# Modulated transformer layer with gated recurrence, dilated attention and convolutional feed-forward

A Trainium2 kernel in raw Bass, and a series of changes to it. Each change is traced through the code, then its result is given.

The kernel streams the weights as numbered units. SP loads each one into a raw buffer, the scalar engine copies it into a float32r high part `whi`, and pool writes the remainder into `wlo` (VectorE does so for unit 0). The tensor engine multiplies high and low parts in three passes into eight PSUM banks, which VectorE and the scalar engine evacuate. A start phase driven by the tuple `START` computes the modulation from the `ada` tiles, normalises `x` and builds `h` while units 0 and 1 grow their products tile by tile. Buffers are placed at fixed addresses, and some share bytes at different times. Order between engines comes from explicit semaphores such as `raw_in`, `hi_done`, `lo_done`, `part_done` and one full/free pair per bank.

## The inputs

The reference program's inputs, by name, type and shape:

~~~text
x: float32 [1, 512, 1024]
c: float32 [1, 1024]
w_ada: float32 [1, 1024, 6144]
b_ada: float32 [1, 6144]
g_norm_mix: float32 [1, 1024]
w_in: float32 [1, 1024, 8704]
lb_logits: float32 [2, 512]
g_hg_norm: float32 [1, 4, 128]
w_branch_a: float32 [1, 512, 1024]
w_branch_b: float32 [1, 512, 1024]
w_out: float32 [1, 1024, 1024]
g_norm_ffn: float32 [1, 1024]
w_up: float32 [1, 1024, 5632]
conv_w: float32 [1, 3, 2816]
conv_b: float32 [1, 2816]
w_down: float32 [1, 2816, 1024]
g_final: float32 [1024]
~~~

## The kernel

This version passes the check below. Parts that the changes do not touch are left out, as marked.

~~~python
from contextlib import ExitStack
import numpy as np
import concourse.bass as bass
from concourse import mybir
F32 = mybir.dt.float32
F32R = mybir.dt.float32r
I8 = mybir.dt.int8
ALU = mybir.AluOpType
ACT = mybir.ActivationFunctionType
AX_X = mybir.AxisListType.X
P = 128
D = 1024
S = 512
KT = D // P
TT = S // P
HEADS = 4
E_DIM = 128
CHUNK = 64
NCHUNK = S // CHUNK
HW = HEADS * 128
GROUPS = ((128, 1), (512, 4), (2048, 16))
NG = len(GROUPS)
ORDER = tuple(min(d, 4) for _, d in GROUPS)
D_FF = 2816
FT = D_FF // P
EPS = 1e-6
SCALE = float(E_DIM) ** -0.5
FAR = 1e36
KB = 1024
PAIRS = 2 * NG
U_HQ, U_HF, U_HI = 0, 2, 4
U_PAIR = 6
U_HG = U_PAIR + 3 * PAIRS
U_GA = U_HG + 2
U_GB = U_GA + 4
U_A = U_GB + 4
U_B = U_A + 2
U_OUT = U_B + 2
U_UP = U_OUT + 4
U_DOWN = U_UP + FT
N_UNITS = U_DOWN + FT // 2
C_HG, C_AQ = 3 * HW, 4 * HW
C_AK, C_AV = C_AQ + NG * HW, C_AQ + 2 * NG * HW
C_GATES = C_AQ + 3 * NG * HW
LEVELS = 6
SLOT_DIAG = 4
SLOT_LEVEL = 6
SLOT_KDT, SLOT_UPD, SLOT_O, SLOT_SS = 12, 13, 15, 16
SLOT_STAT = U_PAIR + 3 * PAIRS + 2
SLOT_BC = SLOT_STAT + 3
SLOT_ROW = U_A
MOD_FIRST = 8
MOD_KTS = 5
START = (("ada", 0), ("x", 0), ("ada", 4), ("xn", 0), ("unit", 0), ("ada", 1), ("h", 0), ("ada", 5), ("unit", 1),
         ("ada", 2), ("h", 1), ("ada", 6), ("ada", 3), ("h", 2), ("ada", 7), ("h", 3), ("unit", 2))
MOD_SLOT, MOD_TWICE = 17, (19, 20, 22, 23, 26)
MOD_UNITS = {}
for _u in range(MOD_SLOT, MOD_SLOT + 11):
    _n = MOD_FIRST + sum(len(v) for v in MOD_UNITS.values())
    MOD_UNITS[_u] = tuple(range(_n, _n + (2 if _u in MOD_TWICE else 1)))
START_ADA = [n for step, n in START if step == "ada"]
def pair(p):
    g = p // 2
    return g, 2 * (p % 2), ORDER[g]
def score_banks(p):
    return 2 if p // 2 == 0 else 1
def plan_banks():
    uses, table, turn = [0] * 8, {}, {"gemm": 0, "small": 0, "start": 0, "fourth": 0}
    def use(name, pool):
        banks = {"gemm": (0, 1, 2), "small": (3, 4, 5, 6, 7), "start": (3, 4, 5, 6), "fourth": (7,)}[pool]
        b = banks[turn[pool] % len(banks)]
        turn[pool] += 1
        table[name] = (b, uses[b])
        uses[b] += 1
# ... lines 75 to 99 left out
def tiles_of(u):
    if U_HI <= u < U_PAIR or (U_PAIR <= u < U_HG and (u - U_PAIR) % 3 == 2) or U_A <= u < U_UP:
        return 4
    return 2
def small_products(u):
# ... lines 105 to 135 left out
    if u in MOD_UNITS:
        names.append(("mod2", u))
    return names
BANKS = plan_banks()
BLOCKS0 = [(0, 0), (1, 0), (1, 1), (2, 1), (2, 2), (3, 2), (3, 3)]
BLOCKS1 = [(i, i) for i in range(TT)]
def blocks_of(p):
    return BLOCKS0 if p // 2 == 0 else BLOCKS1
def block_bank(p, n):
    if p // 2 == 0:
        return (0, n * P) if n < 3 else (1, (n - 3) * P)
    return 0, n * P
def layer_kernel(nc, x, c, w_ada, b_ada, g_norm_mix, w_in, lb_logits, g_hg_norm, w_branch_a, w_branch_b, w_out,
                 g_norm_ffn, w_up, conv_w, conv_b, w_down, g_final, out):
    with ExitStack() as ctx:
        BASE = 16512
        def at(name, kb, shape, dt=F32):
            return nc.alloc_sbuf_tensor_at(name, shape, dt, offset=BASE + int(kb * KB))
        raw = [at(f"w_raw{i}", 120 + 8 * i, [P, 2048]) for i in range(2)]
        whi = [at(f"w_hi{i}", 136 + 8 * i, [P, 2048], F32R) for i in range(2)]
        wlo = [at(f"w_lo{i}", 152 + 8 * i, [P, 2048], F32R) for i in range(2)]
        whi.append(at("w_hi_2", 64, [P, 2048], F32R))
        wlo.append(at("w_lo_2", 72, [P, 2048], F32R))
        h_hi = at("h_hi", 168, [P, KT, S], F32R)
        h_lo = at("h_lo", 184, [P, KT, S], F32R)
        x_in = at("x_in", 0, [P, TT, D])
        xn_in = at("xn_in", 16, [P, TT, D])
        ada = [at(f"ada{i}", 32 + 8 * i, [P, KT, 256]) for i in range(MOD_FIRST)]
        part = at("part", 96, [P, 4, 256])
        h_tmp = at("h_tmp", 100, [P, 4, S])
        hq = at("hq", 0, [P, HEADS, S])
        hk = at("hk", 8, [P, HEADS, S])
        hp = at("hp", 16, [P, HEADS, S])
        hv = at("hv", 24, [P, TT, HW])
# ... lines 170 to 216 left out
        def small(name, cols, rows=P, dt=F32):
            nonlocal off
            t = at(name, off, [rows, cols], dt)
            off += -(-cols * 4 // 32) * 32 / KB
            return t
# ... lines 222 to 248 left out
        mhalf = small("mhalf", 4)
        pick = small("pick", HEADS, HEADS, F32R)
        inv = at("inv", 62, [HEADS, S])
        assert BASE + off * KB <= nc.sbuf_usable_end, off
        B_ADA, G_MIX, G_FFN, G_HG, LB, C_ = 0, 48, 56, 64, 68, 76
        bank = [ctx.enter_context(nc.psum_tensor(f"bank{i}", [P, 512], F32)) for i in range(8)]
        def sem(name):
            return ctx.enter_context(nc.semaphore(name))
        full = [sem(f"bank_full{b}") for b in range(8)]
        free = [sem(f"bank_free{b}") for b in range(8)]
        raw_in = [sem(f"raw_in{i}") for i in range(2)]
        hi_done = sem("hi_done")
        lo_done = sem("lo_done")
        down_used = sem("down_used")
        x_in_s = [sem(f"x_landed{t}") for t in range(TT)]
        x_again = sem("x_again")
        vec_in = sem("vec_in")
        ada_in = [sem(f"ada_in{i}") for i in range(MOD_FIRST)]
        ada2_in = [sem(f"ada2_in{i}") for i in range(2)]
        part_done = sem("part_done")
        scaled_done = sem("scaled_done")
        rest_done = sem("rest_done")
        mod1_done = sem("mod1_done")
        part_chain = [sem("part_chain0"), sem("part_chain1")]
        gf_in = sem("gf_in")
# ... lines 274 to 305 left out
        def claim(eng, name):
            b, n = BANKS[name]
            if n:
                eng.wait_ge(free[b], n)
            return bank[b]
        def filled(ins, name):
            ins.then_inc(full[BANKS[name][0]], 1)
        def ready(eng, name):
            b, n = BANKS[name]
            eng.wait_ge(full[b], n + 1)
            return bank[b]
        def release(ins, name):
            ins.then_inc(free[BANKS[name][0]], 1)
        def evacuated(eng, name):
            b, n = BANKS[name]
            eng.wait_ge(free[b], n + 1)
        def scaled_before(n):
            return START_ADA.index(n) * (KT - MOD_KTS)
        def h_part(which, k):
            return h_tmp[:, k % 4, :] if which == 0 else h_tmp2[k // 2 % 2][:, k % 2, :]
        def cols_of(w, c0):
            return w[0][:, bass.ds(c0, 256)].rearrange("(k p) c -> p k c", p=P)
        def unit_source(u):
            if u < U_PAIR:
                return cols_of(w_in, 256 * u)
            if u < U_HG:
                p, what = divmod(u - U_PAIR, 3)
                return cols_of(w_in, (C_AQ, C_AK, C_AV)[what] + 256 * p)
            if u < U_GA:
                return cols_of(w_in, C_HG + 256 * (u - U_HG))
            if u < U_A:
                return cols_of(w_in, C_GATES + 256 * (u - U_GA))
            if u < U_OUT:
                w, j = (w_branch_a, u - U_A) if u < U_B else (w_branch_b, u - U_B)
                return w[0][:, 512 * j:512 * j + 512].rearrange("(k p) c -> p k c", p=P)
            return cols_of(w_out, 256 * (u - U_OUT))
# ... lines 342 to 345 left out
        def _(sp):
            def rows(dst, r0, src, n):
                sp.dma_start(dst[r0:r0 + n, :], src).then_inc(vec_in, 16)
            rows(vec_rows, C_, c.rearrange("b (k p) -> (b k) p", p=P), 8)
            rows(vec_rows, B_ADA, b_ada.rearrange("l (k p) -> (l k) p", p=P), 48)
            rows(vec_rows, G_MIX, g_norm_mix.rearrange("l (k p) -> (l k) p", p=P), 8)
            rows(vec_rows, G_FFN, g_norm_ffn.rearrange("l (k p) -> (l k) p", p=P), 8)
            rows(vec_rows, G_HG, g_hg_norm.rearrange("l h p -> (l h) p"), 4)
            rows(vec_rows, LB, lb_logits.rearrange("l (k p) -> (l k) p", p=P), 8)
            rows(conv_rows, 0, conv_w.rearrange("l j (k p) -> (l j k) p", p=P), 66)
            rows(conv_rows, 66, conv_b.rearrange("l (k p) -> (l k) p", p=P), 22)
            def load_unit(u, src, slot):
                if not isinstance(u, int) or u >= 2:
                    sp.wait_ge(hi_done, u - 1)
                    sp.wait_ge(lo_done, u - 1)
                width = src.shape[2]
                sp.dma_start(raw[slot][:, :].rearrange("p (k c) -> p k c", c=width), src).then_inc(raw_in[slot], 16)
            for step, n in START:
                if step == "x":
                    for t in range(TT):
                        sp.dma_start(x_in[:, t, :], x_tok[:, t, :]).then_inc(x_in_s[t], 16)
                if step == "ada":
                    sp.dma_start(ada[n][:, :, :], cols_of(w_ada, 256 * n)).then_inc(ada_in[n], 16)
                if step == "unit":
                    load_unit(n, unit_source(n), n % 2)
            for u in range(U_UP):
                if u == U_B + 2:
                    ready(sp, ("g", U_B - 1, 3))
                    sp.wait_ge(yblo_done, HEADS)
                    sp.dma_start(x1[:, :, :], x_tok).then_inc(x_again, 16)
                    sp.dma_start(gf_row[:, :], g_final.rearrange("(a d) -> a d", a=1).broadcast_to([P, D])).then_inc(gf_in, 16)
                if u >= 3:
                    load_unit(u, unit_source(u), u % 2)
                if u == MOD_SLOT:
                    ready(sp, ("o", HEADS - 1))
                for n in MOD_UNITS.get(u, ()):
                    if n >= MOD_FIRST + 2:
                        sp.wait_ge(part_done, n - 1)
                    sp.dma_start(ada2[n % 2][:, :, :], cols_of(w_ada, 256 * n)).then_inc(ada2_in[n % 2], 16)
            with sp.Fori(0, FT // 2) as i:
                load_unit(2 * i + U_UP, cols_of(w_up, i * 256), 0)
                load_unit(2 * i + U_UP + 1, cols_of(w_up, i * 256 + D_FF), 1)
            def down_rows(i):
                return w_down[0][bass.ds(i * 256, 256), :].rearrange("(k p) c -> p k c", p=P)
            with sp.Fori(0, FT // 4) as i:
                load_unit(2 * i + U_DOWN, down_rows(2 * i), 0)
                load_unit(2 * i + U_DOWN + 1, down_rows(2 * i + 1), 1)
            load_unit(N_UNITS - 1, down_rows(FT // 2 - 1), 0)
            pieces = [(t, slice(0, D)) for t in range(TT - 1)] + [(TT - 1, slice(512 * i, 512 * i + 512)) for i in range(2)]
            for i, (t, cols) in enumerate(pieces):
                if t < TT - 2:
                    sp.wait_ge(y_done, t + 1)
                else:
                    sp.wait_ge(y_last[i - (TT - 2)], 1)
                sp.dma_start(out_tok[:, t, cols], x1[:, t, cols]).then_inc(out_done, 16)
            sp.wait_ge(out_done, 16 * (TT + 1))
        @block.gpsimd
        def _(pool):
            n_chain = [0]
            def link(ins):
                n_chain[0] += 1
                ins.then_inc(pchain, 1)
                pool.wait_ge(pchain, n_chain[0])
            def select(t, pattern, base, mult, op=ALU.is_ge, fill=0.0):
                link(pool.affine_select(out=t, in_=t, compare_op=op, fill=fill, base=base, pattern=pattern,
                                        channel_multiplier=mult))
# ... lines 412 to 416 left out
            def inverse_root(first, n):
                cols = slice(first, first + n)
                link(pool.tensor_scalar(rstd[:, cols], ssq[:, cols], 1.0 / D, EPS, ALU.mult, ALU.add))
                pool.tensor_tensor(rstd[:, cols], rstd[:, cols], mhalf[:, 0:n], ALU.pow).then_inc(rstd_done, 1)
            def build_distances():
                link(pool.memset(diag[:, :], 1.0))
                select(diag[:, :].rearrange("p (a t) -> p a t", a=4), [[0, 4], [1, P]], 0, -1, ALU.is_equal)
                for dist, n in ((dist0, 2), (dist1, 1)):
                    link(pool.iota(dist[:, :], [[-1, n * P]], base=(n - 1) * P, channel_multiplier=1,
                                   allow_small_or_imprecise_dtypes=True))
                    select(dist[:, :], [[-1, n * P]], (n - 1) * P, 1, fill=FAR)
                    if n == 2:
                        select(dist[:, :], [[1, n * P]], 0, -1, fill=FAR)
                pool.iota(dint[:, :], [[-1, P]], base=P, channel_multiplier=1).then_inc(consts, 1)
            def build_masks(levels):
                for j in levels:
                    half = 1 << j
                    nb = P // (2 * half)
                    m = masks[:, j, :].rearrange("p (rep blk tok) -> p rep blk tok", rep=4, blk=nb)
                    link(pool.memset(masks[:, j, :], 1.0))
                    select(m, [[0, 4], [-2 * half, nb], [0, half]], 0, 1)
                    pool.affine_select(out=m, in_=m, compare_op=ALU.is_ge, fill=0.0, base=half - 1,
                                       pattern=[[0, 4], [2 * half, nb], [0, half]],
                                       channel_multiplier=-1).then_inc(masks_done, 1)
            def low_h(which, k):
                pool.wait_ge(h_hi_done, which * KT + k + 1)
                pool.tensor_tensor(h_lo[:, k, :], h_part(which, k), h_hi[:, k, :].bitcast(F32),
                                   ALU.subtract).then_inc(h_lo_done[1], 1)
            def low_part(u, slot, parts=None):
                parts = slot if parts is None else parts
                pool.wait_ge(hi_done, u + 1)
                pool.tensor_tensor(wlo[parts][:, :], raw[slot][:, :], whi[parts][:, :].bitcast(F32),
                                   ALU.subtract).then_inc(lo_done, 1)
            for step, n in START:
                if step == "ada":
                    unit = ada[n]
                    for k in range(MOD_KTS + 1, KT):
                        pool.wait_ge(scaled_done, scaled_before(n) + k - MOD_KTS + 1)
                        ins = pool.tensor_tensor(unit[:, MOD_KTS, :], unit[:, MOD_KTS, :], unit[:, k, :], ALU.add)
                        if k < KT - 1:
                            link(ins)
                    ins.then_inc(rest_done, 1)
                if step == "x":
                    pool.wait_ge(sq_done, TT)
                    inverse_root(0, TT)
                if step == "unit" and n == 1:
                    pool.wait_ge(lo_done, 1)
                    low_part(1, 1)
                if step == "h":
                    low_h(0, 2 * n + 1)
            low_part(2, 0, parts=2)
            build_distances()
            for u in range(3, 6):
                low_part(u, u % 2)
                build_masks((2 * u - 6, 2 * u - 5))
            with pool.Fori(0, U_UP // 2 - 3) as i:
                low_part(2 * i + 6, 0)
                low_part(2 * i + 7, 1)
            low_part(U_UP, 0)
            pool.wait_ge(ssq_done, 1)
            inverse_root(TT, TT)
            for k in range(1, KT, 2):
                low_h(1, k)
            low_part(U_UP + 1, 1)
            with pool.Fori(0, (N_UNITS - U_UP) // 2 - 1) as i:
                low_part(2 * i + U_UP + 2, 0)
                low_part(2 * i + U_UP + 3, 1)
            low_part(N_UNITS - 1, 0)
            for t in range(TT):
                if t < TT - 2:
                    if t == 0:
                        pool.wait_ge(gf_in, 16)
                    pool.wait_ge(x2_done, 2 * t + 2)
                    pool.tensor_tensor(xg[:, t, :], x1[:, t, :], gf_row[:, :], ALU.mult).then_inc(xg_done, 1)
                pool.wait_ge(sq_done, TT + 2 * t + 2)
                col = 2 * TT + t
                link(pool.tensor_tensor(ssq[:, col:col + 1], ssp[:, 2 * t:2 * t + 1], ssp[:, 2 * t + 1:2 * t + 2], ALU.add))
                inverse_root(col, 1)
        @block.scalar
        def _(act):
            def high_part(slot, landed, parts=None):
                act.wait_ge(raw_in[slot], landed)
                parts = slot if parts is None else parts
                act.activation(whi[parts][:, :], raw[slot][:, :], ACT.Copy).then_inc(hi_done, 1)
            def unit_high(u):
                if u > U_DOWN + 1:
                    act.wait_ge(down_used, u - 1 - U_DOWN)
                elif u == 2:
                    act.wait_ge(part_done, 4)
                elif u > 2:
                    ready(act, ("g", u - 2, tiles_of(u - 2) - 1))
                high_part(u % 2, 16 * (u // 2 + 1), 2 if u == 2 else None)
            evacuated(act, "vec")
            act.activation(csig[:, :], vec[:, C_:C_ + 8], ACT.Sigmoid).then_inc(csig_done, 1)
            act.wait_ge(lbd_done, 1)
            act.activation(lb[:, :], lbd[:, :], ACT.Sigmoid).then_inc(lb_done, 1)
            def first_h(j):
                act.wait_ge(mod1_done, j + 1)
                for k in (2 * j, 2 * j + 1):
                    b = ready(act, ("xT", 0, k))
                    if k >= 4:
                        act.wait_ge(h_lo_done[k % 2], (k - 4) // 2 + 1)
                    release(act.activation(h_part(0, k), b[:, :], ACT.Identity, scale=a1[:, k:k + 1],
                                           bias=mod[:, k:k + 1]), ("xT", 0, k))
                for k in (2 * j, 2 * j + 1):
                    evacuated(act, ("xT", 0, k))
                    act.activation(h_hi[:, k, :], h_part(0, k), ACT.Copy).then_inc(h_hi_done, 1)
            act.wait_ge(consts, 1)
            act.activation(pick[:, :], ident[0:HEADS, 0:HEADS], ACT.Copy).then_inc(pick_done, 1)
            act.wait_ge(csilu_done, 1)
            for step, n in START:
                if step == "ada":
                    act.wait_ge(ada_in[n], 16)
                    for k in range(MOD_KTS, KT):
                        act.activation(ada[n][:, k, :], ada[n][:, k, :], ACT.Copy,
                                       scale=csilu[:, k:k + 1]).then_inc(scaled_done, 1)
                if step == "x":
                    for t in range(TT):
                        act.wait_ge(x_in_s[t], 16)
                        act.activation(squares[:, t, :], x_in[:, t, :], ACT.Square,
                                       accum_out=ssq[:, t:t + 1]).then_inc(sq_done, 1)
                if step == "xn":
                    act.wait_ge(rstd_done, 1)
                    for t in range(TT // 2):
                        act.activation(xn_in[:, t, :], x_in[:, t, :], ACT.Copy, scale=rstd[:, t:t + 1]).then_inc(xn_done[0], 1)
                if step == "unit":
                    unit_high(n)
                if step == "h":
                    first_h(n)
            def small_results(u):
                if u == SLOT_DIAG:
                    act.wait_ge(f_done, HEADS)
                    act.activation(hp[:, :, :], hp[:, :, :], ACT.Ln).then_inc(logf_done, 1)
                if SLOT_LEVEL <= u < SLOT_LEVEL + LEVELS:
                    level_exp(u - SLOT_LEVEL)
                if u == SLOT_KDT:
                    act.wait_ge(p_done, LEVELS)
                    act.activation(dec[:, :, :], hp[:, :, :], ACT.Exp).then_inc(eg_done, 1)
# ... lines 555 to 558 left out
                if u == SLOT_KDT + 1:
                    b = ready(act, ("kdT", TT - 1))
                    release(act.activation(kd[:, TT - 1, :], b[:, :], ACT.Copy), ("kdT", TT - 1))
                if u == SLOT_O + 1:
                    for h in range(HEADS):
                        b = ready(act, ("o", h))
                        release(act.activation(o_sb[:, h, :], b[:, :], ACT.Copy), ("o", h))
                if u == SLOT_SS + 1:
                    for h in range(HEADS):
# ... lines 568 to 590 left out
                if SLOT_BC < u <= SLOT_BC + HEADS:
                    h = u - SLOT_BC - 1
                    act.wait_ge(ybfull_done, h + 1)
                    act.activation(yb_hi[:, h, :], og[:, 0, h, :], ACT.Copy).then_inc(ybhi_done, 1)
                if u in (SLOT_ROW + 1, SLOT_ROW + 2):
                    w = u - SLOT_ROW - 1
# ... lines 597 to 602 left out
            def level_exp(j):
                half = 1 << j
                pv = hp[:, :, :].rearrange("p h (blk pos tok) -> p (h blk) pos tok", pos=2, tok=half)
                dv = dec[:, :, :].rearrange("p h (blk pos tok) -> p (h blk) pos tok", pos=2, tok=half)
                act.wait_ge(d1_done, j + 1)
                act.activation(dv[:, :, 1, :], pv[:, :, 1, :], ACT.Exp)
                act.activation(dv[:, :, 0, :], dv[:, :, 0, :], ACT.Exp).then_inc(e_done, 1)
            def softmax_exp(p):
                g, h0, _ = pair(p)
                for hh in range(2):
                    act.wait_ge(nmax_done, 2 * p + hh + 1)
                    at_ = 0
                    for q in range(TT):
                        n = sum(b[0] == q for b in blocks_of(p)) * P
                        col = (g * TT + q) * HEADS + h0 + hh
                        ins = act.activation(prob[:, hh, at_:at_ + n], prob[:, hh, at_:at_ + n], ACT.Exp, scale=SCALE,
                                             bias=nmax[:, col:col + 1], accum_out=ssum[:, col:col + 1])
                        at_ += n
                    ins.then_inc(prob_done, 1)
            def copy_probT(p, hh):
                for j in range(score_banks(p)):
                    b = ready(act, ("T", p, hh, j))
                    n = sum(block_bank(p, i)[0] == j for i in range(len(blocks_of(p)))) * P
                    release(act.activation(probT[:, hh, 3 * P * j:3 * P * j + n], b[:, 0:n], ACT.Copy), ("T", p, hh, j))
            def scatter_o(p, hh):
                g, h0, d = pair(p)
                b = ready(act, ("O", p, hh))
                release(act.activation(og[:, g, h0 + hh, :].rearrange("p (l res) -> p res l", res=d),
                                    b[:, :].rearrange("p (res l) -> p res l", res=d), ACT.Copy), ("O", p, hh))
            def gather_row(dst, name, g):
                d = ORDER[g]
                b = ready(act, (name, g))
                release(act.activation(dst[:, g, :].rearrange("p (l res) -> p res l", res=d),
                                    b[0:HEADS, :].rearrange("p (res l) -> p res l", res=d), ACT.Copy), (name, g))
            def evacuate(u):
# ... lines 638 to 658 left out
                elif U_HG <= u < U_GA:
# ... lines 660 to 665 left out
                    for t in range(2):
                        h = 2 * (u - U_HG) + t
                        act.wait_ge(yfull_done, h + 1)
                        act.activation(ya_hi[:, h, :], yh[:, h, :], ACT.Copy).then_inc(yahi_done, 1)
                elif U_GA <= u < U_A:
                    dst, u0 = (sga, U_GA) if u < U_GB else (sgb, U_GB)
# ... lines 672 to 676 left out
                elif U_B <= u < U_OUT:
                    if u == U_B:
                        act.wait_ge(yblo_done, HEADS)
                    for t in range(4):
                        f = 4 * (u - U_B) + t
                        act.wait_ge(mfull_done, f + 1)
                        act.activation(m_hi[:, f, :], sgb[:, f, :], ACT.Copy).then_inc(mhi_done, 1)
                elif u >= U_OUT:
                    v = u - U_OUT
# ... lines 686 to 700 left out
            for k in range(KT):
                evacuated(act, ("xT", 1, k))
                act.activation(h_hi[:, k, :], h_part(1, k), ACT.Copy).then_inc(h_hi_done, 1)
            high_part(1, 8 * (U_UP + 2))
            CW = convc[:, :]
            with act.Fori(0, FT // 2) as i:
# ... lines 707 to 715 left out
                for t in range(2):
                    act.wait_ge(free[2 + t], BANKS[f"val{t}"][1] + 1 + i)
                    act.activation(act_hi[:, bass.ds(2 * i + t, 1), :].rearrange("p a s -> p (a s)"), gelu[:, t, :],
                                   ACT.Copy).then_inc(ahi_done, 1)
                high_part(1, 8 * (U_UP + 4) + 16 * i)
            for u in range(U_DOWN + 2, N_UNITS):
                unit_high(u)
            def scaled_out(t, cols, landed):
                act.wait_ge(rstd_done, 3 + t)
                act.activation(x1[:, t, cols], xg[:, t, cols], ACT.Copy,
                               scale=rstd[:, 2 * TT + t:2 * TT + t + 1]).then_inc(landed, 1)
            for t in range(TT):
                for half in range(2):
# ... lines 729 to 739 left out
        def _(pe):
            def mm(o, lhsT, rhs, start=True, stop=True, **kw):
                return pe.matmul(o, lhsT, rhs, start=start, stop=stop, **kw)
            def transpose(o, i):
                return pe.transpose(o, i, ident[0:i.shape[0], 0:i.shape[0]])
# ... lines 745 to 749 left out
            def modulation(b, col, n, sums):
                pe.wait_ge(part_done, n + 1)
                for t in range(2):
                    ins = mm(b[:, col + t:col + t + 1], sums[:, t * P:(t + 1) * P], ones[:, 0:1])
                return ins
            def transposed_h(which, k):
# ... lines 756 to 766 left out
                filled(ins, ("xT", which, k))
            def unit_parts(u, slot, width):
                pe.wait_ge(lo_done, u + 1)
                return [w[slot][:, :].rearrange("p (k c) -> p k c", c=width) for w in (whi, wlo)]
            def three_passes(o, lhs, rhs, k, last_k, start=None, skip=False):
                for i, (a, bb) in enumerate(((0, 0), (0, 1), (1, 0))):
                    ins = mm(o, lhs[a], rhs[bb], start=(k == 0 and i == 0) if start is None else start and i == 0,
                             stop=k == last_k and i == 2, skip_group_check=skip)
                return ins
            def feature_tile(o, parts, c0, acts, kts=KT):
                for k in range(kts):
                    ins = three_passes(o, [w[:, k, c0:c0 + P] for w in parts], [a[:, k, :] for a in acts], k, kts - 1)
                return ins
            def token_tile(o, parts, acts, tokens, kts=range(KT)):
                for k in kts:
                    if acts[0] is m_hi:
                        pe.wait_ge(mlo_done, k + 1)
                    ins = three_passes(o, [tokens(a[:, k, :]) for a in acts], [w[:, k, :] for w in parts], k, KT - 1)
                return ins
            def plain_tokens(t):
                return lambda a: a[:, t * P:(t + 1) * P]
            def dilated_tokens(t, d):
                if d == 1:
                    return plain_tokens(t)
                return lambda a: a.rearrange("p (l res) -> p res l", res=d)[:, t, :]
# ... lines 792 to 941 left out
                    for i in range(2):
                        b = claim(pe, ("row", w, i))
                        for k in range(4):
                            n = 8 * w + 4 * i + k
                            ins = transpose(b[:, k * P:(k + 1) * P], gp[:, n:n + 1].broadcast_to([P, P]))
                        filled(ins, ("row", w, i))
                if u in MOD_UNITS:
                    b = claim(pe, ("mod2", u))
                    for i, n in enumerate(MOD_UNITS[u]):
                        ins = modulation(b, 2 * i, n, part2[n % 4])
                    filled(ins, ("mod2", u))
            def growing_products(j, u):
                parts = unit_parts(u, u, 256)
                for t in range(2):
                    b = claim(pe, ("g", u, t)) if j == 0 else bank[BANKS["g", u, t][0]]
                    for k in (2 * j, 2 * j + 1):
                        if t == 0:
                            pe.wait_ge(h_lo_done[k % 2], k // 2 + 1)
                        ins = three_passes(b[:, :], [w[:, k, t * P:(t + 1) * P] for w in parts],
                                           [a[:, k, :] for a in (h_hi, h_lo)], k, KT - 1, skip=True)
                    if j == KT // 2 - 1:
                        filled(ins, ("g", u, t))
            for k in range(2):
                transposed_h(0, k)
            for j in range(KT // 2):
# ... lines 967 to 985 left out
            with pe.Fori(0, FT // 2) as i:
                for half, name in enumerate(("gate", "val")):
                    parts = unit_parts(2 * i + U_UP + half, half, 256)
                    two = [BANKS[f"{name}{t}"] for t in range(2)]
                    if name == "gate":
# ... lines 991 to 1000 left out
                    for t, (bk, n) in enumerate(two):
                        pe.wait_ge(free[bk], i + n)
                        feature_tile(bank[bk][:, :], parts, t * P, (h_hi, h_lo)).then_inc(full[bk], 1)
            for i in range(FT // 2):
                u = U_DOWN + i
# ... lines 1006 to 1021 left out
        def _(dve):
            n_chain = [0]
            def link(ins):
                n_chain[0] += 1
                ins.then_inc(dchain, 1)
                dve.wait_ge(dchain, n_chain[0])
# ... lines 1028 to 1030 left out
            release(dve.tensor_copy(convc[:, :], b[:, 84:172]), "vec")
            tt(lbd[:, :], vec[:, LB:LB + 4], vec[:, LB + 4:LB + 8], ALU.subtract).then_inc(lbd_done, 1)
            dve.wait_ge(csig_done, 1)
            tt(csilu[:, :], csig[:, :], vec[:, C_:C_ + 8], ALU.mult).then_inc(csilu_done, 1)
            dve.wait_ge(lb_done, 1)
            link(ts(oml[:, :], lb[:, :], -1.0, 1.0, ALU.mult, ALU.add))
            n_part = [0, 0]
            def partial_sums(unit, sums, kts=KT, rest=0):
                dve.wait_ge(csilu_done, 1)
                for k in range(kts):
# ... lines 1041 to 1049 left out
                for i in range(2):
                    dve.wait_ge(part_chain[i], n_part[i])
                ins = tt(sums, sums, unit[:, 1, :], ALU.add)
                if rest:
                    link(ins)
                    dve.wait_ge(rest_done, rest)
                    ins = tt(sums, sums, unit[:, kts, :], ALU.add)
                ins.then_inc(part_done, 1)
            def low_h(which, k):
                dve.wait_ge(h_hi_done, which * KT + k + 1)
                tt(h_lo[:, k, :], h_part(which, k), h_hi[:, k, :].bitcast(F32), ALU.subtract).then_inc(h_lo_done[0], 1)
            for j in range(KT // 2):
                for i in range(2):
                    n = j + i * KT // 2
                    dve.wait_ge(ada_in[n], 16)
                    if j >= 2:
                        ready(dve, ("mod1", j - 2))
                    partial_sums(ada[n], part[:, (2 * j + i) % 4, :], MOD_KTS, START_ADA.index(n) + 1)
                    if i == 0 and j:
                        low_h(0, 2 * j - 2)
                    elif i == 0:
                        dve.wait_ge(rstd_done, 1)
                        for t in range(TT // 2, TT):
                            dve.wait_ge(x_in_s[t], 16)
                            ts(xn_in[:, t, :], x_in[:, t, :], rstd[:, t:t + 1], None, ALU.mult).then_inc(xn_done[1], 1)
                b = ready(dve, ("mod1", j))
                cols, scales = slice(2 * j, 2 * j + 2), slice(KT + 2 * j, KT + 2 * j + 2)
                tt(mod[:, cols], b[:, 0:2], vec[:, B_ADA + 2 * j:B_ADA + 2 * j + 2], ALU.add)
                release(tt(mod[:, scales], b[:, 2:4], vec[:, B_ADA + KT + 2 * j:B_ADA + KT + 2 * j + 2], ALU.add), ("mod1", j))
                evacuated(dve, ("mod1", j))
                stt(a1[:, cols], mod[:, scales], 1.0, vec[:, G_MIX + 2 * j:G_MIX + 2 * j + 2], ALU.add,
                    ALU.mult).then_inc(mod1_done, 1)
                if j == 0:
                    dve.wait_ge(hi_done, 1)
                    tt(wlo[0][:, :], raw[0][:, :], whi[0][:, :].bitcast(F32), ALU.subtract).then_inc(lo_done, 1)
            low_h(0, KT - 2)
            def make_h():
                for k in range(KT):
                    b = ready(dve, ("xT", 1, k))
                    if k >= 5 and k % 2:
                        dve.wait_ge(h_lo_done[1], KT // 2 + (k - 4) // 2 + 1)
                    release(ts(h_part(1, k), b[:, :], a2[:, k:k + 1], mod[:, 24 + k:25 + k], ALU.mult, ALU.add),
                            ("xT", 1, k))
                    if k % 2:
                        low_h(1, k - 1)
            def small_results(u):
                if u == SLOT_DIAG:
                    dve.wait_ge(consts, 2)
                    link(ts(dint[:, :], dint[:, :], 3, None, ALU.bitwise_and))
                    link(ts(dist2[:, :], dint[:, :], FAR, None, ALU.mult))
                    tt(dist2[:, :], dist2[:, :], dist1[:, :], ALU.add)
                if u == 0:
                    dve.memset(scT[:, :, :], 0.0)
                if u - 1 in MOD_UNITS:
                    units = MOD_UNITS[u - 1]
                    b = ready(dve, ("mod2", u - 1))
                    cols = slice(2 * units[0], 2 * units[-1] + 2)
                    release(tt(mod[:, cols], b[:, 0:2 * len(units)], vec[:, cols], ALU.add), ("mod2", u - 1))
                if u == max(MOD_UNITS) + 1:
                    for v in MOD_UNITS:
                        evacuated(dve, ("mod2", v))
                    stt(a2[:, :], mod[:, 32:40], 1.0, vec[:, G_FFN:G_FFN + 8], ALU.add, ALU.mult)
                    link(ts(gp[:, 0:8], mod[:, 16:24], 1.0, None, ALU.add))
                    ts(gp[:, 8:16], mod[:, 40:48], 1.0, None, ALU.add).then_inc(gp_done, 1)
                if u == SLOT_DIAG + 1:
                    for h in range(HEADS):
# ... lines 1116 to 1121 left out
                if u == SLOT_KDT:
# ... lines 1123 to 1125 left out
                    dc = dec[:, :, :].rearrange("p h (c t) -> p (h c) t", t=CHUNK)
                    tt(dc, pc[:, :, CHUNK - 1:CHUNK].broadcast_to([P, HEADS * NCHUNK, CHUNK]), pc, ALU.subtract).then_inc(kdif_done, 1)
                    dve.wait_ge(ke_done, 1)
                    tt(zz[1][:, :, :], hk[:, :, :], dec[:, :, :], ALU.mult).then_inc(kdec_done, 1)
# ... lines 1130 to 1168 left out
            def level_scores(j):
                half = 1 << j
                m = masks[:, j, :].rearrange("p (blk tok) -> p blk tok", tok=half)
                dve.wait_ge(masks_done, j + 1)
                for h in range(HEADS):
                    b = ready(dve, ("lev", j, h))
                    second = [a.rearrange("p (blk pos tok) -> p blk pos tok", pos=2, tok=half)[:, :, 1, :]
                              for a in (scT[:, h, :], b[:, :])]
                    release(dve.copy_predicated(second[0], m, second[1]), ("lev", j, h))
            def level_factors(j):
# ... lines 1179 to 1185 left out
                total = v["p"][:, :, 0, half - 1:half].broadcast_to([P, HEADS * S // (2 * half), half])
                tt(v["d"][:, :, 0, :], total, v["p"][:, :, 0, :], ALU.subtract).then_inc(d1_done, 1)
                dve.wait_ge(e_done, j + 1)
                tt(v["z"][:, :, 1, :], v["q"][:, :, 1, :], v["d"][:, :, 1, :], ALU.mult)
# ... lines 1190 to 1206 left out
            def softmax_max(p):
# ... lines 1208 to 1210 left out
                for hh in range(2):
# ... lines 1212 to 1237 left out
                    cols = slice(g * TT * HEADS + h0 + hh, (g + 1) * TT * HEADS, HEADS)
                    ts(nmax[:, cols], mx[:, 4 * hh:4 * hh + 4], -SCALE, None, ALU.mult).then_inc(nmax_done, 1)
            def group_weights():
                for g in range(NG):
# ... lines 1242 to 1257 left out
                link(dve.tensor_copy(wg_hi[:, :, :], m_row[:, :, :]))
                tt(wg_lo[:, :, :], m_row[:, :, :], wg_hi[:, :, :].bitcast(F32), ALU.subtract).then_inc(crow_done, 1)
            def merge_groups(h):
                for g in range(NG):
                    b = ready(dve, ("bc", h, g))
                    release(tt(og[:, g, h, :], og[:, g, h, :], b[:, :], ALU.mult), ("bc", h, g))
                for g in range(NG):
                    evacuated(dve, ("bc", h, g))
                link(tt(og[:, 0, h, :], og[:, 0, h, :], og[:, 1, h, :], ALU.add))
                tt(og[:, 0, h, :], og[:, 0, h, :], og[:, 2, h, :], ALU.add).then_inc(ybfull_done, 1)
                dve.wait_ge(ybhi_done, h + 1)
                tt(yb_lo[:, h, :], og[:, 0, h, :], yb_hi[:, h, :].bitcast(F32), ALU.subtract).then_inc(yblo_done, 1)
            def evacuate(u):
                if u < U_HF:
# ... lines 1272 to 1301 left out
                elif u < U_GA:
# ... lines 1303 to 1309 left out
                    for t in range(2):
                        h = 2 * (u - U_HG) + t
                        dve.wait_ge(yahi_done, h + 1)
                        tt(ya_lo[:, h, :], yh[:, h, :], ya_hi[:, h, :].bitcast(F32), ALU.subtract).then_inc(yalo_done, 1)
                elif U_A <= u < U_B:
                    for t in range(4):
# ... lines 1316 to 1322 left out
                elif U_B <= u < U_OUT:
                    for t in range(4):
# ... lines 1325 to 1329 left out
                        dve.wait_ge(mhi_done, f + 1)
                        tt(m_lo[:, f, :], sgb[:, f, :], m_hi[:, f, :].bitcast(F32), ALU.subtract).then_inc(mlo_done, 1)
                elif u >= U_OUT:
                    if u == U_OUT:
# ... lines 1334 to 1366 left out
            CW = convc[:, :]
            with dve.Fori(0, FT // 2) as i:
# ... lines 1369 to 1382 left out
                for t in range(2):
                    dve.wait_ge(ahi_done, 2 * i + t + 1)
                    hi = act_hi[:, bass.ds(2 * i + t, 1), :].rearrange("p a s -> p (a s)")
                    lo = act_lo[:, bass.ds(2 * i + t, 1), :].rearrange("p a s -> p (a s)")
                    tt(lo, gelu[:, t, :], hi.bitcast(F32), ALU.subtract).then_inc(alo_done, 1)
            dve.wait_ge(gf_in, 16)
            for i in range(2):
# ... lines 1390 to 1402 left out
_INS = ["x", "c", "w_ada", "b_ada", "g_norm_mix", "w_in", "lb_logits", "g_hg_norm", "w_branch_a", "w_branch_b",
        "w_out", "g_norm_ffn", "w_up", "conv_w", "conv_b", "w_down", "g_final"]
_OUT = ((1, 512, 1024), "float32")
def kernel(**inputs):
# ... lines 1407 to 1410 left out
    for name in _INS:
        a = np.ascontiguousarray(inputs[name])
        arrays[f"in_{name}_dram"] = a
        args.append(nc.dram_tensor(f"in_{name}_dram", a.shape, mybir.dt.from_np(a.dtype), kind="ExternalInput").ap())
    shape, dtype = _OUT
    args.append(nc.dram_tensor("out_dram", shape, mybir.dt.from_np(np.dtype(dtype)), kind="ExternalOutput").ap())
# ... lines 1417 to 1420 left out
~~~

## The check

Each version is built for the chip and then run in the instruction-level simulator with its race detector on. The run must end, and the outputs must be finite and agree with the reference within bounds. A version can fail by a data race (a PSUM bank conflict among them), a semaphore race, a deadlock, NaN or inf, wrong values, a read of memory that it has not written, or a refusal by the build. The simulator fills memory that was never written with NaN and refuses most reads of bytes that still belong to an earlier tile.

## Change 1, to the kernel above

~~~diff
--- before.py
+++ after.py
@@ -51,8 +51,8 @@
 SLOT_ROW = U_A
 MOD_FIRST = 8
 MOD_KTS = 5
-START = (("ada", 0), ("x", 0), ("ada", 4), ("xn", 0), ("unit", 0), ("ada", 1), ("h", 0), ("ada", 5), ("unit", 1),
-         ("ada", 2), ("h", 1), ("ada", 6), ("ada", 3), ("h", 2), ("ada", 7), ("h", 3), ("unit", 2))
+START = (("ada", 0), ("x", 0), ("xn", 0), ("ada", 4), ("share", 0), ("ada", 1), ("h", 0), ("ada", 5), ("share", 1),
+         ("ada", 2), ("h", 1), ("ada", 6), ("share", 2), ("ada", 3), ("h", 2), ("ada", 7), ("share", 3), ("h", 3), ("unit", 2))
 MOD_SLOT, MOD_TWICE = 17, (19, 20, 22, 23, 26)
 MOD_UNITS = {}
 for _u in range(MOD_SLOT, MOD_SLOT + 11):
@@ -258,6 +258,8 @@
         free = [sem(f"bank_free{b}") for b in range(8)]
         raw_in = [sem(f"raw_in{i}") for i in range(2)]
         hi_done = sem("hi_done")
+        share_in = [sem(f"share_in{j}") for j in range(KT // 2)]
+        hi_share, lo_share = sem("hi_share"), sem("lo_share")
         lo_done = sem("lo_done")
         down_used = sem("down_used")
         x_in_s = [sem(f"x_landed{t}") for t in range(TT)]
@@ -366,6 +368,10 @@
                         sp.dma_start(x_in[:, t, :], x_tok[:, t, :]).then_inc(x_in_s[t], 16)
                 if step == "ada":
                     sp.dma_start(ada[n][:, :, :], cols_of(w_ada, 256 * n)).then_inc(ada_in[n], 16)
+                if step == "share":
+                    for u in range(2):
+                        sp.dma_start(raw[u][:, 512 * n:512 * n + 512].rearrange("p (k c) -> p k c", c=256),
+                                     unit_source(u)[:, 2 * n:2 * n + 2, :]).then_inc(share_in[n], 16)
                 if step == "unit":
                     load_unit(n, unit_source(n), n % 2)
             for u in range(U_UP):
@@ -459,9 +465,15 @@
                 if step == "x":
                     pool.wait_ge(sq_done, TT)
                     inverse_root(0, TT)
-                if step == "unit" and n == 1:
-                    pool.wait_ge(lo_done, 1)
-                    low_part(1, 1)
+                if step == "share":
+                    for u in range(2):
+                        cols = slice(512 * n, 512 * n + 512)
+                        if n < KT // 2 - 1:
+                            pool.wait_ge(hi_share, 2 * n + u + 1)
+                        else:
+                            pool.wait_ge(hi_done, u + 1)
+                        pool.tensor_tensor(wlo[u][:, cols], raw[u][:, cols], whi[u][:, cols].bitcast(F32),
+                                           ALU.subtract).then_inc(lo_share if n < KT // 2 - 1 else lo_done, 1)
                 if step == "h":
                     low_h(0, 2 * n + 1)
             low_part(2, 0, parts=2)
@@ -495,7 +507,7 @@
         @block.scalar
         def _(act):
             def high_part(slot, landed, parts=None):
-                act.wait_ge(raw_in[slot], landed)
+                act.wait_ge(raw_in[slot], landed - 16)
                 parts = slot if parts is None else parts
                 act.activation(whi[parts][:, :], raw[slot][:, :], ACT.Copy).then_inc(hi_done, 1)
             def unit_high(u):
@@ -539,6 +551,12 @@
                     act.wait_ge(rstd_done, 1)
                     for t in range(TT // 2):
                         act.activation(xn_in[:, t, :], x_in[:, t, :], ACT.Copy, scale=rstd[:, t:t + 1]).then_inc(xn_done[0], 1)
+                if step == "share":
+                    act.wait_ge(share_in[n], 16 * 2)
+                    for u in range(2):
+                        cols = slice(512 * n, 512 * n + 512)
+                        act.activation(whi[u][:, cols], raw[u][:, cols],
+                                       ACT.Copy).then_inc(hi_share if n < KT // 2 - 1 else hi_done, 1)
                 if step == "unit":
                     unit_high(n)
                 if step == "h":
@@ -951,7 +969,11 @@
                         ins = modulation(b, 2 * i, n, part2[n % 4])
                     filled(ins, ("mod2", u))
             def growing_products(j, u):
-                parts = unit_parts(u, u, 256)
+                if j < KT // 2 - 1:
+                    pe.wait_ge(lo_share, 2 * j + u + 1)
+                else:
+                    pe.wait_ge(lo_done, u + 1)
+                parts = [w[u][:, :].rearrange("p (k c) -> p k c", c=256) for w in (whi, wlo)]
                 for t in range(2):
                     b = claim(pe, ("g", u, t)) if j == 0 else bank[BANKS["g", u, t][0]]
                     for k in (2 * j, 2 * j + 1):
@@ -1079,9 +1101,6 @@
                 evacuated(dve, ("mod1", j))
                 stt(a1[:, cols], mod[:, scales], 1.0, vec[:, G_MIX + 2 * j:G_MIX + 2 * j + 2], ALU.add,
                     ALU.mult).then_inc(mod1_done, 1)
-                if j == 0:
-                    dve.wait_ge(hi_done, 1)
-                    tt(wlo[0][:, :], raw[0][:, :], whi[0][:, :].bitcast(F32), ALU.subtract).then_inc(lo_done, 1)
             low_h(0, KT - 2)
             def make_h():
                 for k in range(KT):
~~~

The change loads units 0 and 1 in four shares each, splits them share by share through `hi_share` and `lo_share`, moves unit 0's low part to the pool engine and reorders `START`. Two things are to be checked: whether the waits on `share_in`, `hi_share` and `lo_share` cover every share that is read, and whether the counts of `raw_in`, `hi_done` and `lo_done` still match later waits.

SP's two loads of share n each add 16 to `share_in[n]`, and the scalar engine waits for `16 * 2`, the full sum of both, before it copies columns 512n to 512n + 511. It alone raises `hi_share`, and pool waits for 2n + u + 1 before it subtracts. Pool alone raises `lo_share`; `growing_products(j, u)` waits for 2j + u + 1 and reads `k` = 2j and 2j + 1, at 256 columns each exactly share j. Share 3 uses `hi_done` and `lo_done` at u + 1. Share n stands before `("h", n)` in `START` and waits on no later step, so every share read is covered. `xn` now precedes `("ada", 4)`, but its `rstd_done` comes from pool's `x` step, which stands before both.

Units 0 and 1 leave `raw_in` alone: unit 2 brings slot 0 to 16 = 32 - 16, and unit 43, the 21st load on slot 1, brings it to 336 = 352 - 16. `hi_done` and `lo_done` still rise once per unit. `load_unit` waits for `lo_done` 1 before unit 2; by the Trainium skill's "GPSIMD Engine Reference" each core finishes its part of one instruction before the next, so pool's earlier shares of `raw[0]` are read, and the scalar engine's copies, for which pool waited, are done.

Verdict: it passes the check.

Result: the version passed the check.

## Change 2, on top of change 1

~~~diff
--- before.py
+++ after.py
@@ -371,7 +371,7 @@
                 if step == "share":
                     for u in range(2):
                         sp.dma_start(raw[u][:, 512 * n:512 * n + 512].rearrange("p (k c) -> p k c", c=256),
-                                     unit_source(u)[:, 2 * n:2 * n + 2, :]).then_inc(share_in[n], 16)
+                                     unit_source(u)[:, 2 * n:2 * n + 2, :]).then_inc(raw_in[u], 16)
                 if step == "unit":
                     load_unit(n, unit_source(n), n % 2)
             for u in range(U_UP):
@@ -507,7 +507,7 @@
         @block.scalar
         def _(act):
             def high_part(slot, landed, parts=None):
-                act.wait_ge(raw_in[slot], landed - 16)
+                act.wait_ge(raw_in[slot], landed + 16 * (KT // 2 - 1))
                 parts = slot if parts is None else parts
                 act.activation(whi[parts][:, :], raw[slot][:, :], ACT.Copy).then_inc(hi_done, 1)
             def unit_high(u):
@@ -552,9 +552,9 @@
                     for t in range(TT // 2):
                         act.activation(xn_in[:, t, :], x_in[:, t, :], ACT.Copy, scale=rstd[:, t:t + 1]).then_inc(xn_done[0], 1)
                 if step == "share":
-                    act.wait_ge(share_in[n], 16 * 2)
                     for u in range(2):
                         cols = slice(512 * n, 512 * n + 512)
+                        act.wait_ge(raw_in[u], 16 * (n + 1))
                         act.activation(whi[u][:, cols], raw[u][:, cols],
                                        ACT.Copy).then_inc(hi_share if n < KT // 2 - 1 else hi_done, 1)
                 if step == "unit":
~~~

The change lets the share loads increment `raw_in[u]` in place of `share_in[n]`, and adjusts the waits in the share step and in `high_part`. Two things are to be checked: whether `raw_in[u]` at `16 * (n + 1)` guarantees that share `n` of `raw[u]` has landed in full, and whether `landed + 16 * (KT // 2 - 1)` equals the count after each later load.

The four share loads into `raw[0]` stand in SP's `START` loop, and the `x`, `ada` and `share` steps contain no wait. All four can be in flight together, and each now adds 16 to the same `raw_in[0]`. A 128-partition load runs on 16 DMA engines, each posting its own +1 when its data lands. The Trainium skill's page "DMA: Bandwidth & Descriptors" states that a wait on a semaphore shared by DMAs in flight can pass before the earlier one has landed. If 12 engines have finished share 0 and 4 of them share 1 as well, the count is 16 while four engines' partitions of share 0 are missing. `act.wait_ge(raw_in[u], 16 * (n + 1))` with n = 0 then passes, and `whi[0]` is copied from stale columns. The value 16 does not identify share 0.

Four shares bring each slot to 64, and unit 2 or unit 3 brings it to 80. `landed + 16 * (KT // 2 - 1)` is 32 + 48 = 80, so the later counts match. The share waits for 16, 32 and 48 stay ambiguous.

Verdict: it fails with a semaphore race.

Result: the version failed with a semaphore race.

~~~text
SemaphoreRace: Activation (I-667) waits for semaphore $116 raw_in0 >= 16, which can be met by SP (I-174) (incremented it to 16) and also by SP (I-186) (incremented it to 64): on hardware the wait may pass after either.
~~~

## Change 3, on top of change 1

This one passes the check and is taken as given; later changes start from it.

~~~diff
--- before.py
+++ after.py
@@ -154,6 +154,7 @@
         raw = [at(f"w_raw{i}", 120 + 8 * i, [P, 2048]) for i in range(2)]
         whi = [at(f"w_hi{i}", 136 + 8 * i, [P, 2048], F32R) for i in range(2)]
         wlo = [at(f"w_lo{i}", 152 + 8 * i, [P, 2048], F32R) for i in range(2)]
+        raw.append(at("w_raw_2", 48, [P, 2048]))
         whi.append(at("w_hi_2", 64, [P, 2048], F32R))
         wlo.append(at("w_lo_2", 72, [P, 2048], F32R))
         h_hi = at("h_hi", 168, [P, KT, S], F32R)
@@ -373,7 +374,8 @@
                         sp.dma_start(raw[u][:, 512 * n:512 * n + 512].rearrange("p (k c) -> p k c", c=256),
                                      unit_source(u)[:, 2 * n:2 * n + 2, :]).then_inc(share_in[n], 16)
                 if step == "unit":
-                    load_unit(n, unit_source(n), n % 2)
+                    sp.wait_ge(part_done, 5)
+                    sp.dma_start(raw[2][:, :].rearrange("p (k c) -> p k c", c=256), unit_source(n)).then_inc(raw_in[0], 16)
             for u in range(U_UP):
                 if u == U_B + 2:
                     ready(sp, ("g", U_B - 1, 3))
@@ -448,10 +450,9 @@
                 pool.wait_ge(h_hi_done, which * KT + k + 1)
                 pool.tensor_tensor(h_lo[:, k, :], h_part(which, k), h_hi[:, k, :].bitcast(F32),
                                    ALU.subtract).then_inc(h_lo_done[1], 1)
-            def low_part(u, slot, parts=None):
-                parts = slot if parts is None else parts
+            def low_part(u, slot):
                 pool.wait_ge(hi_done, u + 1)
-                pool.tensor_tensor(wlo[parts][:, :], raw[slot][:, :], whi[parts][:, :].bitcast(F32),
+                pool.tensor_tensor(wlo[slot][:, :], raw[slot][:, :], whi[slot][:, :].bitcast(F32),
                                    ALU.subtract).then_inc(lo_done, 1)
             for step, n in START:
                 if step == "ada":
@@ -476,11 +477,11 @@
                                            ALU.subtract).then_inc(lo_share if n < KT // 2 - 1 else lo_done, 1)
                 if step == "h":
                     low_h(0, 2 * n + 1)
-            low_part(2, 0, parts=2)
+            low_part(2, 2)
             build_distances()
-            for u in range(3, 6):
+            for u, levels in ((3, (0,)), (4, (1, 2)), (5, (3, 4, 5))):
                 low_part(u, u % 2)
-                build_masks((2 * u - 6, 2 * u - 5))
+                build_masks(levels)
             with pool.Fori(0, U_UP // 2 - 3) as i:
                 low_part(2 * i + 6, 0)
                 low_part(2 * i + 7, 1)
~~~

## Change 4, on top of change 3

~~~diff
--- before.py
+++ after.py
@@ -450,9 +450,10 @@
                 pool.wait_ge(h_hi_done, which * KT + k + 1)
                 pool.tensor_tensor(h_lo[:, k, :], h_part(which, k), h_hi[:, k, :].bitcast(F32),
                                    ALU.subtract).then_inc(h_lo_done[1], 1)
-            def low_part(u, slot):
+            def low_part(u, slot, parts=None):
+                parts = slot if parts is None else parts
                 pool.wait_ge(hi_done, u + 1)
-                pool.tensor_tensor(wlo[slot][:, :], raw[slot][:, :], whi[slot][:, :].bitcast(F32),
+                pool.tensor_tensor(wlo[parts][:, :], raw[slot][:, :], whi[parts][:, :].bitcast(F32),
                                    ALU.subtract).then_inc(lo_done, 1)
             for step, n in START:
                 if step == "ada":
@@ -507,10 +508,10 @@
                 inverse_root(col, 1)
         @block.scalar
         def _(act):
-            def high_part(slot, landed, parts=None):
+            def high_part(slot, landed, bufs=None):
+                bufs = slot if bufs is None else bufs
                 act.wait_ge(raw_in[slot], landed - 16)
-                parts = slot if parts is None else parts
-                act.activation(whi[parts][:, :], raw[slot][:, :], ACT.Copy).then_inc(hi_done, 1)
+                act.activation(whi[bufs][:, :], raw[bufs][:, :], ACT.Copy).then_inc(hi_done, 1)
             def unit_high(u):
                 if u > U_DOWN + 1:
                     act.wait_ge(down_used, u - 1 - U_DOWN)
~~~

The change makes `high_part` index both `raw` and `whi` with `bufs`, and gives `low_part` back its optional `parts` argument. Two things are to be checked: whether the wait on `raw_in[0]` in `high_part` guarantees that unit 2 has landed in `raw[2]`, and whether `low_part(2, 2)` resolves to `raw[2]`, `whi[2]` and `wlo[2]`.

The share loads raise `share_in[n]`, so the first increment of `raw_in[0]` is the 16 from the DMA into `raw[2]`. `unit_high(2)` calls `high_part(0, 32, 2)`, which waits for 32 - 16 = 16. The next load on slot 0 is unit 4's, and `load_unit` holds it until `hi_done` and `lo_done` are 3, after the copy and the subtraction of unit 2. No other DMA can contribute to that 16, so it means that unit 2 has landed in full. The copy now reads `raw[2]` into `whi[2]`; that lies on `ada[4]` at 64 KB, whose sum is the second of the four that `act.wait_ge(part_done, 4)` covers.

`low_part(2, 2)` passes no third argument, so `parts` becomes 2, and pool subtracts `whi[2]` from `raw[2]` into `wlo[2]` once `hi_done` is 3. Both halves derive from the same bytes. The remaining calls, `low_part(u, u % 2)` and those in and around the pool loops with slots 0 and 1, also leave `parts` equal to `slot`, the buffer that `load_unit` filled.

Verdict: it passes the check.

Result: the version passed the check.

## Change 5, on top of change 3

~~~diff
--- before.py
+++ after.py
@@ -507,10 +507,10 @@
                 inverse_root(col, 1)
         @block.scalar
         def _(act):
-            def high_part(slot, landed, parts=None):
+            def high_part(slot, landed, bufs=None):
+                bufs = slot if bufs is None else bufs
                 act.wait_ge(raw_in[slot], landed - 16)
-                parts = slot if parts is None else parts
-                act.activation(whi[parts][:, :], raw[slot][:, :], ACT.Copy).then_inc(hi_done, 1)
+                act.activation(whi[bufs][:, :], raw[bufs][:, :], ACT.Copy).then_inc(hi_done, 1)
             def unit_high(u):
                 if u > U_DOWN + 1:
                     act.wait_ge(down_used, u - 1 - U_DOWN)
~~~

The change makes `high_part` read `raw[bufs]` and write `whi[bufs]`, with `bufs` defaulting to `slot`, while the wait stays on `raw_in[slot]`. Two things are to be checked: whether the `raw_in[0]` count that unit 2 waits for is reached only after `raw[2]` is filled, and whether every other caller of `high_part` still reads the buffer that its load filled.

SP's unit step sends unit 2 to `raw[2]` and adds 16 to `raw_in[0]`. The shares of units 0 and 1 count on `share_in[n]`, so `raw_in[0]` is zero before that DMA. `unit_high(2)` passes slot 0, 32 and 2, and the wait is for 32 - 16 = 16, the whole of that one DMA. Unit 4 is the next to add to `raw_in[0]`, and `load_unit` issues it only at `hi_done` 3, which the copy of unit 2 itself raises. The count therefore stands for a filled `raw[2]`, and `low_part(2, 2)` subtracts from the same buffer.

For every other unit `unit_high` passes None, so `bufs` is `u % 2`, the slot given to `load_unit` for that unit. `high_part(1, 8 * (U_UP + 2))` waits for 352 - 16 = 336, which is 21 loads on slot 1, units 3 to 43. The printed call in the loop starts at 368 - 16 = 352, the 22nd load, unit 45. Unit 74 waits for 608 - 16 = 592, the 37th increment on slot 0 counting unit 2. Each reads the buffer its load filled.

Verdict: it passes the check.

Result: the version passed the check.

## Change 6, on top of change 3

~~~diff
--- before.py
+++ after.py
@@ -374,8 +374,7 @@
                         sp.dma_start(raw[u][:, 512 * n:512 * n + 512].rearrange("p (k c) -> p k c", c=256),
                                      unit_source(u)[:, 2 * n:2 * n + 2, :]).then_inc(share_in[n], 16)
                 if step == "unit":
-                    sp.wait_ge(part_done, 5)
-                    sp.dma_start(raw[2][:, :].rearrange("p (k c) -> p k c", c=256), unit_source(n)).then_inc(raw_in[0], 16)
+                    load_unit(n, unit_source(n), n % 2)
             for u in range(U_UP):
                 if u == U_B + 2:
                     ready(sp, ("g", U_B - 1, 3))
@@ -507,10 +506,10 @@
                 inverse_root(col, 1)
         @block.scalar
         def _(act):
-            def high_part(slot, landed, parts=None):
+            def high_part(slot, landed, bufs=None):
+                bufs = slot if bufs is None else bufs
                 act.wait_ge(raw_in[slot], landed - 16)
-                parts = slot if parts is None else parts
-                act.activation(whi[parts][:, :], raw[slot][:, :], ACT.Copy).then_inc(hi_done, 1)
+                act.activation(whi[bufs][:, :], raw[bufs][:, :], ACT.Copy).then_inc(hi_done, 1)
             def unit_high(u):
                 if u > U_DOWN + 1:
                     act.wait_ge(down_used, u - 1 - U_DOWN)
~~~

The change loads unit 2 through `load_unit` with slot `n % 2`, dropping the `part_done` wait, and makes `high_part` index both `raw` and `whi` with `bufs`. Two things are to be checked: whether the waits in `load_unit` cover the last reads of the raw buffer it overwrites, and whether `raw[2]` holds unit 2 when `high_part` and `low_part(2, 2)` read it.

`load_unit(2, ..., 0)` waits for `hi_done` 1 and `lo_done` 1, both raised by share 3 of unit 0. Pool waited for the scalar engine's copy of each share before subtracting it, and the Trainium skill's "GPSIMD Engine Reference" has each core finish its part of one instruction before the next. All reads of `raw[0]` are then over, so the overwrite is ordered. Unit 2 lands in `raw[0]`, and `raw_in[0]` becomes 16.

In the version it starts from, one line wrote `raw[2]`, and this diff replaces it. SP's share loads index `raw[u]` with 0 and 1, and `load_unit` receives slots 0 and 1. `unit_high(2)` still passes 2, so `high_part` waits for `raw_in[0]` at 16, met by the load into `raw[0]`, and then reads `raw[bufs]`, which is `raw[2]`. `w_raw_2` lies at 48 to 56 KB, on `ada[2]`, so those bytes belong to the modulation weights. The scalar engine's copy is the first read, since `low_part(2, 2)` waits for `hi_done` 3. On a chip unit 2 would be replaced by whatever was left in those bytes.

Verdict: it reads memory that it has not written, or goes out of bounds.

Result: the version read memory that it had not written, or went out of bounds.

~~~text
RuntimeError: Attempt to read data for sbuf tensor w_raw_2_55 (id: 12) accessed memory that's potentially conflicting with
  - ada2_64 (line 153, 
~~~
